# A change to a kernel

A Trainium2 kernel in Tile for eight cores. Each change is traced through the code before it is run; then its result is given, and at the end why.

## The inputs

From the reference program:

~~~python
D_MODEL = 1024
BATCH = 1
SEQ = 2048
DEPTH = 1
D_MIX = D_MODEL
SB_HEADS = 8
SB_HEAD_DIM = 64
SB_WIDTH = SB_HEADS * SB_HEAD_DIM
DF_HEADS = 4
DF_HEAD_DIM = 64
DF_V_DIM = 2 * DF_HEAD_DIM
DF_QK_WIDTH = DF_HEADS * 2 * DF_HEAD_DIM
DF_WIDTH = DF_HEADS * DF_V_DIM
IN_COLS = 4 * SB_WIDTH + 2 * DF_QK_WIDTH + 2 * DF_WIDTH
BLOCK_Q = 128
EPS = 1e-6
kernel_name = "hybrid_stickbreak_diffattn_adaln_block"
_drawn_inputs = setup_float32
def setup_float32(seed: int = 0) -> dict:
    key = jax.random.key(0)
    ks = jax.random.split(key, 16)
    f32 = jnp.float32
    d = D_MODEL
    return {
        "x": jax.random.normal(ks[0], (BATCH, SEQ, d), f32),
        "c": jax.random.normal(ks[1], (BATCH, d), f32),
        "norm_g": 1.0 + 0.02 * jax.random.normal(ks[2], (DEPTH, d), f32),
        "w_ada": 0.5 * d ** -0.5 * jax.random.normal(ks[3], (DEPTH, d, 3 * d), f32),
        "b_ada": 0.01 * jax.random.normal(ks[4], (DEPTH, 3 * d), f32),
        "w_in": d ** -0.5 * jax.random.normal(ks[5], (DEPTH, d, IN_COLS), f32),
        "q_norm_g": 1.0 + 0.02 * jax.random.normal(ks[6], (DEPTH, DF_HEAD_DIM), f32),
        "k_norm_g": 1.0 + 0.02 * jax.random.normal(ks[7], (DEPTH, DF_HEAD_DIM), f32),
        "lambda_q1": 0.1 * jax.random.normal(ks[8], (DEPTH, DF_HEAD_DIM), f32),
        "lambda_k1": 0.1 * jax.random.normal(ks[9], (DEPTH, DF_HEAD_DIM), f32),
        "lambda_q2": 0.1 * jax.random.normal(ks[10], (DEPTH, DF_HEAD_DIM), f32),
        "lambda_k2": 0.1 * jax.random.normal(ks[11], (DEPTH, DF_HEAD_DIM), f32),
        "subln_g": 1.0 + 0.02 * jax.random.normal(ks[12], (DEPTH, DF_V_DIM), f32),
        "w_out": D_MIX ** -0.5 * jax.random.normal(ks[13], (DEPTH, D_MIX, d), f32),
    }
def setup_float32(seed=0):
    import zlib
    import numpy as np
    out = dict(_drawn_inputs(seed))
    spreads = {}
    factors = {'norm_g': 6.337,
     'b_ada': 6.082,
     'q_norm_g': 8.0,
     'k_norm_g': 8.0,
     'lambda_q1': 5.718,
     'lambda_k1': 64.0,
     'lambda_q2': 64.0,
     'subln_g': 36.298,
     'lambda_k2': 8.0}
    for name, (base, spread) in spreads.items():
        noise = np.random.default_rng([zlib.crc32(name.encode()), seed]).standard_normal(out[name].shape)
        drawn = base * np.exp(spread * noise) if base else spread * noise
        out[name] = __import__('jax').numpy.asarray(drawn.astype(out[name].dtype))
    for name, factor in factors.items():
        out[name] = (out[name] * factor).astype(out[name].dtype)
    return out
def setup_inputs():
    return {k: jnp.asarray(v).astype(jnp.bfloat16) for k, v in setup_float32(0).items()}
~~~

## The kernel

This version passes the check below.

~~~python
import itertools
import math
import ml_dtypes
import numpy as np
import concourse.bass as bass
from concourse import mybir
from concourse.libnrt import TRN2_NUM_CORES_PER_NODE, PhysicalAddress, get_dma_mask_from_physical, logical_to_physical_core_id
AF = mybir.ActivationFunctionType
OP = mybir.AluOpType
AX = mybir.AxisListType
BF = mybir.dt.bfloat16
FH = mybir.dt.float16
F32 = mybir.dt.float32
ALL = ("core_a", "core_b", "hbm")
GROUPS = [list(range(8))]
NEG = -1.0e30
EPS = 1e-6
LAM_INIT = 0.8 - 0.6 * math.exp(0.0)
NW = 512
C_SQ, C_SK, C_DQ, C_DK, C_SV, C_SG, C_DG, C_DV = 0, 64, 128, 192, 256, 320, 384, 448
def input_shard_spec():
    return {"w_ada": (None, None, ALL), "b_ada": (None, ALL)}
def _tables():
    i = np.arange(128)
    r, c = i[:, None], i[None, :]
    ident = (r == c).astype(np.float32)
    m_gt = np.where(r > c, NEG, 0.0)
    m_lt = np.where(c > r, NEG, 0.0)
    zero = np.zeros((128, 128))
    bft = np.stack([ident, m_gt, zero, zero, zero, m_lt, np.where(r >= c, -NEG, 0.0)], 1).astype(ml_dtypes.bfloat16)
    before = (r < c).astype(np.float32)
    tri = (r >= c).astype(np.float32)
    dmat = (r == c - 1).astype(np.float32) - ident
    edge = ((r == 127) & (c == 0)).astype(np.float32)
    shift = (r == c - 1).astype(np.float32)
    cpat = np.where(c < 16, 1.0, np.where((c == 16) & (r == 127), 1.0, 0.0))
    fht = np.stack([ident, tri, 0.5 * dmat, 0.5 * edge, 0.5 * shift, cpat, before], 1).astype(np.float16)
    s = np.arange(2048)
    slope = np.stack([(2.0 ** (-2.0 * (core // 2 + 1))) * s for core in range(8)]).astype(np.float16)
    parity = np.array([[1.0 - core % 2, core % 2] for core in range(8)], np.float32)
    return bft, fht, slope, parity
def kernel(tc, ins, outs):
    nc = tc.nc
    out = outs[0]
    x, w_in, w_out, w_ada = ins["x"], ins["w_in"], ins["w_out"], ins["w_ada"]
    bft_np, fht_np, slope_np, par_np = _tables()
    bft_d = nc.inline_tensor(bft_np, name="tab_bf")
    fht_d = nc.inline_tensor(fht_np, name="tab_fh")
    slope_d = nc.inline_tensor(slope_np, name="tab_slope")
    par_d = nc.inline_tensor(par_np, name="tab_par")
    mm = nc.tensor.matmul
    ET = mybir.EngineType
    with (
        tc.sbuf_pool(name="const", bufs=1) as cp,
        tc.sbuf_pool(name="work", bufs=2) as wp,
        tc.sbuf_pool(name="work4", bufs=6) as wp4,
        tc.psum_pool(name="big", bufs=6) as pb,
        tc.psum_pool(name="acc", bufs=1) as pa,
        tc.manual_schedule(engines={ET.Activation, ET.PE, ET.DVE, ET.Pool}),
    ):
        pid = nc.sync.partition_id()
        pid2, pidm = pid // 2, pid % 2
        def big(dtype=F32, shape=(128, 512)):
            return pb.tile(list(shape), dtype, tag="big", name="big")
        pre = tc.sbuf_pool(name="pre", bufs=1)
        pp = pre.__enter__()
        bft = cp.tile([128, 7, 128], BF, name="bft")
        fht = cp.tile([128, 7, 128], FH, name="fht")
        xo = pp.tile([128, 2, 1024], BF, name="xo")
        wa = pp.tile([128, 8, 384], BF, name="wa")
        W = pp.tile([128, 8, NW], BF, name="W")
        cT = cp.tile([128, 8], BF, name="cT")
        ba = cp.tile([128, 3], BF, name="ba")
        ng = cp.tile([128, 8], BF, name="ng")
        w3 = w_in[0, :, :].rearrange("(k p) c -> p k c", p=128)
        def load_x(h, eng, p):
            for c in (2 * h, 2 * h + 1):
                eng.dma_start(out=xo[(c % 2) * 64 : (c % 2) * 64 + 64, h, :], in_=x[0, bass.ds(p * 64 + c * 512, 64), :])
        wa3 = w_ada[0, :, :].rearrange("(k p) c -> p k c", p=128)
        nc.scalar.dma_start(out=wa[:, 0:4, :], in_=wa3[:, 0:4, :])
        load_x(0, nc.sync, pid)
        nc.sync.dma_start(out=wa[:, 4:8, :], in_=wa3[:, 4:8, :])
        nc.scalar.dma_start(out=cT[:], in_=ins["c"][0, :].rearrange("(k p) -> p k", p=128), allow_slow_non_contiguous=True)
        nc.scalar.dma_start(out=ba[:], in_=ins["b_ada"][0, :].rearrange("(k p) -> p k", p=128), allow_slow_non_contiguous=True)
        nc.scalar.dma_start(out=fht[:, 0, :], in_=fht_d[:, 0, :])
        for c0, src in ((C_SQ, 0), (C_SK, 512), (C_DQ, 2048), (C_DK, 2560)):
            nc.sync.dma_start(out=W[:, :, c0 : c0 + 64], in_=w3[:, :, bass.ds(pid * 64 + src, 64)])
        nc.sync.dma_start(out=ng[:], in_=ins["norm_g"][0, :].rearrange("(k p) -> p k", p=128), allow_slow_non_contiguous=True)
        apid = nc.scalar.partition_id()
        apid2, apidm = apid // 2, apid % 2
        def second_loads():
            for t in (xo[0:1, 1, 0:1], xo[64:65, 1, 0:1], W[0:1, 0, 256:512], fht[0:1, 1, 0:1], bft[0:1, 0, 0:1]):
                nc.vector.memset(t, 0.0)
            load_x(1, nc.sync, pid)
            for c0, src in ((C_SV, 1024), (C_SG, 1536), (C_DV, 3072), (C_DG, 3584)):
                nc.sync.dma_start(out=W[:, :, c0 : c0 + 64], in_=w3[:, :, bass.ds(pid * 64 + src, 64)])
            nc.sync.dma_start(out=fht[:, 1:7, :], in_=fht_d[:, 1:7, :])
            nc.sync.dma_start(out=bft[:], in_=bft_d[:])
        QA = cp.tile([128, 2048], FH, name="QA")
        KA = cp.tile([128, 2048], FH, name="KA")
        qkT = cp.tile([128, 2, 2048], FH, name="qkT")
        qT, kT = qkT[:, 0, :], qkT[:, 1, :]
        phalf = cp.tile([128, 8], F32, name="phalf")
        nc.vector.memset(phalf[:], -0.5)
        warm = cp.tile([128, 1], F32, name="warm")
        nc.scalar.activation(warm[:], phalf[:, 0:1], AF.Square)
        gq = cp.tile([64, 2], BF, name="gq")
        nc.sync.dma_start(out=gq[:, 0:1], in_=ins["q_norm_g"][0, :].unsqueeze(1))
        nc.sync.dma_start(out=gq[:, 1:2], in_=ins["k_norm_g"][0, :].unsqueeze(1))
        lamv = cp.tile([128, 4, 64], BF, name="lamv")
        for i, n in enumerate(("lambda_q1", "lambda_k1", "lambda_q2", "lambda_k2")):
            nc.sync.dma_start(out=lamv[:, i, :], in_=ins[n][0:1, :].broadcast_to([128, 64]))
        for t in (KA, QA):
            nc.vector.memset(t[64:128, :], 0.0)
        Y = cp.tile([128, 16, NW], FH, name="Y")
        Vt = cp.tile([128, 16, 130], FH, name="Vt")
        nc.vector.memset(Vt[:, :, 128:130], 1.0)
        onf = cp.tile([128, 128], F32, name="onf")
        nc.vector.memset(onf[:], 1.0)
        nc.vector.memset(KA[96:97, :], 1.0)
        subg = cp.tile([128, 64], BF, name="subg")
        nc.sync.dma_start(out=subg[:], in_=ins["subln_g"][0:1, bass.ds(pidm * 64, 64)].broadcast_to([128, 64]))
        par = cp.tile([128, 2], F32, name="par")
        nc.sync.dma_start(out=par[:], in_=par_d[bass.ds(pid, 1), :].broadcast_to([128, 2]))
        ident, m_gt, p_ge = bft[:, 0, :], bft[:, 1, :], bft[:, 6, :]
        m_lt = bft[:, 2:6, :].rearrange("p a k -> p (a k)")
        identh, tri, dmat, edge, shift, cpat, before = (fht[:, i, :] for i in range(7))
        small = cp.tile([128, 3], F32, name="small")
        pm = big()
        for j in range(3):
            for k in range(8):
                mm(pm[:, j : j + 1], wa[:, k, j * 128 : (j + 1) * 128], cT[:, k : k + 1], start=k == 0, stop=k == 7)
        ss = cp.tile([128, 2], F32, name="ss")
        rr = cp.tile([128, 2], F32, name="rr")
        xs = pp.tile([128, 2, 1024], FH, name="xs")
        xTo = pp.tile([128, 4, 8, 64], FH, name="xTo")
        xT = [cp.tile([128, 8, 8, 64], FH, name=f"xT{c}") for c in range(4)]
        alls = cp.tile([128, 8, 3], F32, name="alls")
        ss2 = cp.tile([128, 2], F32, name="ss2")
        def prep_sq(h):
            sq = pp.tile([128, 1024], BF, name=f"sqx{h}")
            nc.scalar.activation(sq[:, 0:512], xo[:, h, 0:512], AF.Square, accum_out=ss[:, h : h + 1])
            nc.vector.scalar_tensor_tensor(sq[:, 512:], xo[:, h, 512:], 1.0, xo[:, h, 512:], OP.mult, OP.mult, accum_out=ss2[:, h : h + 1])
        def prep(h):
            nc.vector.tensor_tensor(ss[:, h : h + 1], ss[:, h : h + 1], ss2[:, h : h + 1], OP.add)
            nc.vector.tensor_scalar(ss[:, h : h + 1], ss[:, h : h + 1], 1.0 / 1024, EPS, OP.mult, OP.add)
            nc.gpsimd.tensor_tensor(rr[:, h : h + 1], ss[:, h : h + 1], phalf[:, 0:1], OP.pow)
        def prep_x(h):
            nc.vector.tensor_scalar_mul(xs[:, h, :], xo[:, h, :], rr[:, h : h + 1])
        def prep_t(h):
            for g, copy in ((0, nc.vector.tensor_copy), (4, nc.scalar.copy)):
                tp = big(FH, (128, 4, 128))
                for k in range(4):
                    nc.tensor.transpose(tp[:, k, :], xs[:, h, (g + k) * 128 : (g + k + 1) * 128], identh)
                copy(
                    xTo[:, 2 * h : 2 * h + 2, g : g + 4, :].rearrange("p t k s -> p k t s"),
                    tp[:].rearrange("p k (t s) -> p k t s", t=2),
                )
        ctx0 = tc.collective(replica_groups=GROUPS, shared_outs=[alls[:]] + [t[:] for t in xT], sems=6)
        cc = ctx0.__enter__()
        prep_sq(0)
        prep(0)
        prep_x(0)
        nc.vector.tensor_tensor(small[:], pm[:, 0:3], ba[:], OP.add)
        prep_t(0)
        idle = big()
        for k in range(6):
            mm(idle[:], identh, xs[:, 0, 0:512], start=True, stop=True)
        mod = cp.tile([128, 24], F32, name="mod")
        A = cp.tile([128, 8], F32, name="A")
        shb = pp.tile([128, 8, 128], FH, name="shb")
        Wp = cp.tile([128, 8, NW], FH, name="Wp")
        bias = cp.tile([128, NW], F32, name="bias")
        accn = [0]
        def acc_bank():
            accn[0] += 1
            return pa.tile([128, 512], F32, name="accA" if accn[0] % 2 else "accB")
        VG = (256, NW)
        bT = cp.tile([128, 1], F32, name="bT")
        def proj_sb(c, fill=(), half=None):
            ps = big()
            q0 = c * 512
            fill = list(fill)
            if half:
                fill = [lambda: None, half]
            for k in range(8):
                mm(ps[:], Wp[:, k, 0:128], xT[c][:, k, :, :].rearrange("p r s -> p (r s)"), start=k == 0, stop=k == 7)
                if k % 2 and fill:
                    fill.pop(0)()
            nc.scalar.activation(kT[0:64, q0 : q0 + 512], ps[64:128, :], AF.Identity, bias=bT[64:128, :])
            nc.scalar.activation(qT[0:64, q0 : q0 + 512], ps[0:64, :], AF.Identity, bias=bT[0:64, :], scale=0.125)
        def proj(b, part, fill=()):
            a, e = part
            c, i = b // 4, b % 4
            ps = acc_bank()
            fill = list(fill)
            for k in range(8):
                lt = xT[c][:, k, 2 * i : 2 * i + 2, :].rearrange("p r s -> p (r s)")
                mm(ps[:, 0 : e - a], lt, Wp[:, k, a:e], start=k == 0, stop=k == 7)
                if k % 2 and fill:
                    fill.pop(0)()
            nc.vector.tensor_tensor(Y[:, b, a:e], ps[:, 0 : e - a], bias[:, a:e], OP.add)
            for u in fill:
                u()
        def proj_d(c, hf, fill=()):
            ps = acc_bank()
            fill = list(fill)
            for i in range(2):
                for k in range(8):
                    lt = xT[c][:, k, 4 * hf + 2 * i : 4 * hf + 2 * i + 2, :].rearrange("p r s -> p (r s)")
                    mm(ps[:, i * 128 : i * 128 + 128], lt, Wp[:, k, C_DQ : C_DQ + 128], start=k == 0, stop=k == 7)
                    if k % 4 == 3 and fill:
                        fill.pop(0)()
            b = 4 * c + 2 * hf
            nc.vector.tensor_tensor(
                Y[:, b : b + 2, C_DQ : C_DQ + 128], ps[:, 0:256].rearrange("p (b d) -> p b d", b=2),
                bias[:, C_DQ : C_DQ + 128].unsqueeze(1).broadcast_to([128, 2, 128]), OP.add,
            )
            for u in fill:
                u()
        def fold_qk():
            pbias = big()
            for c0 in (C_DQ, C_DK):
                for k in range(8):
                    mm(pbias[:, c0 : c0 + 64], shb[:, k, :], W[:, k, c0 : c0 + 64], start=k == 0, stop=k == 7)
            for k in range(8):
                mm(pbias[:, 0:1], W[:, k, 0:128], shb[:, k, 0:1], start=k == 0, stop=k == 7)
            nc.vector.tensor_copy(bias[:, 128:256], pbias[:, 128:256])
            nc.vector.tensor_scalar_mul(bT[0:64, :], pbias[0:64, 0:1], 0.125)
            nc.vector.tensor_copy(bT[64:128, :], pbias[64:128, 0:1])
        def scale_qk():
            for k in range(8):
                nc.vector.tensor_scalar_mul(Wp[:, k, 0:256], W[:, k, 0:256], A[:, k : k + 1])
        def scale_vg():
            for k in range(8):
                nc.vector.tensor_scalar_mul(Wp[:, k, 256:NW], W[:, k, 256:NW], A[:, k : k + 1])
        def fold_vg():
            pbias = big()
            for c0 in (C_SV, C_SG, C_DV, C_DG):
                for k in range(8):
                    mm(pbias[:, c0 - 256 : c0 - 192], shb[:, k, :], W[:, k, c0 : c0 + 64], start=k == 0, stop=k == 7)
            nc.scalar.copy(bias[:, 256:NW], pbias[:, 0:256])
        ns, yns = {}, {}
        gqk = cp.tile([64, 1], F32, name="gqk")
        def norms_a(c, hf):
            yq = Y[:, 4 * c + 2 * hf : 4 * c + 2 * hf + 2, C_DQ : C_DQ + 128]
            if hf == 0:
                ns[c] = wp.tile([128, 8], F32, name="s2n")
            sq = wp.tile([128, 2, 128], F32, name="sqn")
            nc.vector.tensor_tensor(sq[:], yq, yq, OP.mult)
            s1 = wp.tile([128, 4], F32, name="s1n")
            nc.vector.tensor_reduce(s1[:], sq[:].rearrange("p b (j d) -> p (b j) d", j=2), AX.X, OP.add)
            nc.vector.tensor_scalar(s1[:], s1[:], 1.0 / 64, EPS, OP.mult, OP.add)
            nc.gpsimd.tensor_tensor(ns[c][:, 4 * hf : 4 * hf + 4], s1[:], phalf[:, 0:4], OP.pow)
        def norms_b(c):
            bs = slice(4 * c, 4 * c + 4)
            yn = yns[c] = wp.tile([128, 4, 2, 64], FH, name="yn")
            nc.vector.tensor_tensor(
                yn[:], Y[:, bs, C_DQ : C_DQ + 128].rearrange("p b (j d) -> p b j d", j=2),
                ns[c][:].rearrange("p (b j) -> p b j", j=2).unsqueeze(3).broadcast_to([128, 4, 2, 64]), OP.mult,
            )
        def transposes(c):
            q0 = c * 512
            yn = yns[c]
            tp = big(FH, (128, 4, 128))
            for i in range(4):
                nc.tensor.transpose(tp[:, i, :], yn[:, i, :, :].rearrange("p j d -> p (j d)"), identh)
            tpf = tp[:].rearrange("p a s -> p (a s)")
            nc.scalar.copy(KA[0:64, q0 : q0 + 512], tpf[64:128, :])
            nc.vector.tensor_scalar_mul(QA[0:64, q0 : q0 + 512], tpf[0:64, :], gqk[:])
        def gather(c):
            cc.remote_dma_broadcast_einops(xT[c][:], xTo[:, c, :, :], remote_sem=cc.sems[c], repeat="R p k s -> S p k R s")
        cc.remote_dma_broadcast_einops(alls[:], small[:], remote_sem=cc.sems[4], repeat="R p f -> S p R f")
        for k, sem in ((0, cc.sems[0]), (4, cc.sems[5])):
            cc.remote_dma_broadcast_einops(xT[0][:, k : k + 4], xTo[:, 0, k : k + 4, :], remote_sem=sem, repeat="R p k s -> S p k R s")
        cc.wait_inc(cc.sems[4], 16, acquire=[alls[:]])
        gather(1)
        for t in (qT, kT):
            nc.gpsimd.memset(t[64:128, :], 0.0)
        nc.gpsimd.memset(QA[64:65, :], 1.0)
        nc.sync.dma_start(out=KA[64:65, :], in_=slope_d[bass.ds(pid, 1), :])
        nc.vector.tensor_copy(mod[:].rearrange("p (r j) -> p r j", j=3), alls[:])
        second_loads()
        nc.vector.tensor_scalar_add(A[:], mod[:, 8:16], 1.0)
        nc.vector.tensor_tensor(A[:], A[:], ng[:], OP.mult)
        nc.scalar.copy(shb[:], mod[:, 0:8].unsqueeze(2).broadcast_to([128, 8, 128]))
        cc.wait_inc(cc.sems[0], 16, acquire=[xT[0][:, 0:4]])
        cc.wait_inc(cc.sems[5], 16, acquire=[xT[0][:, 4:8]])
        scale_qk()
        proj_sb(0, half=fold_qk)
        cc.wait_inc(cc.sems[1], 16, acquire=[xT[1][:]])
        proj_d(0, 0)
        proj_d(0, 1)
        prep_sq(1)
        nc.scalar.activation(warm[:], phalf[:, 0:1], AF.Softplus)
        prep(1)
        norms_a(0, 0)
        proj_d(1, 0)
        prep_x(1)
        proj_d(1, 1)
        norms_a(0, 1)
        nc.vector.scalar_tensor_tensor(gqk[:], gq[:, 0:1], 0.125, gq[:, 1:2], OP.mult, OP.mult)
        proj_sb(1)
        prep_t(1)
        gather(2)
        gather(3)
        scale_vg()
        fold_vg()
        norms_b(0)
        cc.wait_inc(cc.sems[2], 16, acquire=[xT[2][:]])
        cc.wait_inc(cc.sems[3], 16, acquire=[xT[3][:]])
        ctx0.__exit__(None, None, None)
        lp = cp.tile([128, 2, 64], F32, name="lp")
        ls = cp.tile([128, 2], F32, name="ls")
        subs = cp.tile([128, 64], F32, name="subs")
        def lam_sums():
            nc.vector.tensor_tensor(lp[:], lamv[:, 0::2, :], lamv[:, 1::2, :], OP.mult)
            nc.vector.tensor_reduce(ls[:], lp[:], AX.X, OP.add)
            nc.vector.tensor_scalar_min(ls[:], ls[:], 88.0)
            nc.vector.tensor_scalar_mul(subs[:], subg[:], 0.5 * (1.0 - LAM_INIT))
        le, lam, nlam, kap, fac, epsk, thr = (cp.tile([128, 2 - (n > 0)], F32, name=f"dc{n}") for n in range(7))
        def head_constants():
            nc.scalar.activation(le[:], ls[:], AF.Exp)
            v = nc.vector
            return [
                lambda: v.scalar_tensor_tensor(lam[:], le[:, 0:1], LAM_INIT, le[:, 1:2], OP.add, OP.subtract),
                lambda: v.tensor_scalar_mul(nlam[:], lam[:], -1.0),
                lambda: v.tensor_tensor(kap[:], lam[:], nlam[:], OP.max),
                lambda: v.tensor_scalar_max(kap[:], kap[:], 1.0),
                lambda: v.reciprocal(kap[:], kap[:]),
                lambda: v.scalar_tensor_tensor(fac[:], nlam[:], par[:, 1:2], par[:, 0:1], OP.mult, OP.add),
                lambda: v.tensor_tensor(fac[:], fac[:], kap[:], OP.mult),
                lambda: v.tensor_scalar(epsk[:], kap[:], kap[:], EPS, OP.mult, OP.mult),
                lambda: v.tensor_scalar_mul(thr[:], kap[:], 2.0**60),
                lambda: v.tensor_scalar_max(epsk[:], epsk[:], 1.0e-30),
                lambda: v.tensor_scalar(thr[:], thr[:], thr[:], 2.0, OP.mult, OP.mult),
            ]
        pre.__exit__(None, None, None)
        late = tc.sbuf_pool(name="late", bufs=1, reuse_waits="tile")
        lp_ = late.__enter__()
        wr = lp_.tile([128, 8, 512], BF, name="wr")
        xr = cp.tile([128, 4, 512], BF, name="xr")
        def late_loads():
            nc.scalar.dma_start(out=wr[:], in_=w_out[0, :, :].rearrange("(k p) c -> p k c", p=128)[:, :, bass.ds(apidm * 512, 512)])
            for c in range(4):
                nc.scalar.dma_start(out=xr[:, c, :], in_=x[0, bass.ds(apid2 * 128 + c * 512, 128), bass.ds(apidm * 512, 512)])
        dv = cp.tile([128, 16, 64], FH, name="dv")
        Gs = [cp.tile([128, 4, 128], FH, name=f"Gs{i}") for i in range(2)]
        send = [lp_.tile([128, 4, 2, 256], FH, name=f"send{i}") for i in range(2)]
        sd_f = {c: send[c % 2][:].rearrange("p j t f -> p (j t f)") for c in (2, 3)}
        send_d = {c: t[:, 0:1536].rearrange("p (j t f) -> p j t f", t=2, f=192) for c, t in sd_f.items()}
        send_s = {c: t[:, 1536:2048].rearrange("p (j t f) -> p j t f", t=2, f=64) for c, t in sd_f.items()}
        sps = [cp.tile([128, 1280 + 2048 * c], FH, name=f"sp{c}") for c in range(4)]
        recv = [xT[2 + c // 2][:, 4 * (c % 2) : 4 * (c % 2) + 4, :, :].rearrange("p a k s -> p (a k s)").rearrange("p (r f) -> p r f", f=256) for c in range(4)]
        recv_f = {c: recv[c].rearrange("p r f -> p (r f)") for c in (2, 3)}
        recv_d = {c: t[:, 0:1536].rearrange("p (r f) -> p r f", f=192) for c, t in recv_f.items()}
        recv_s = [t[:, 1536:2048].rearrange("p (r f) -> p r f", f=64) for t in (recv_f[3], recv_f[2])]
        recv_s.insert(1, cp.tile([128, 8, 64], FH, name="recv_s")[:])
        slots = [xT[0][:].rearrange("p r k s -> p (r k s)"), qkT[:].rearrange("p a s -> p (a s)")]
        slots += [Wp[:].rearrange("p k c -> p (k c)"), xT[1][:].rearrange("p r k s -> p (r k s)")]
        full = [t.rearrange("p (r f) -> p r f", r=8).bitcast(BF) for t in slots]
        vals = [xT[0], cp.tile([128, 8, 8, 64], FH, name="vals")]
        def sp_view(c, i):
            f = max(0, i - 4 * c)
            base = i * 512 if f == 0 else 4 * c * 512 + sum(512 - 128 * g for g in range(f))
            return sps[c][:, base : base + 512 - 128 * f], f
        def vdiff(c):
            pd = big()
            for i in range(4):
                b = 4 * c + i
                o = pd[:, i * 64 : i * 64 + 64]
                mm(o, dmat, Y[:, b, C_SV : C_SV + 64], start=True, stop=b == 0)
                if b > 0:
                    mm(o, edge, Y[:, b - 1, C_SV : C_SV + 64], start=False, stop=True)
            nc.scalar.copy(dv[:, 4 * c : 4 * c + 4, :], pd[:, 0:256].rearrange("p (b d) -> p b d", d=64))
        def scores(c, i, lhs, rhs, kk, mask):
            f = max(0, i - 4 * c)
            ps = big()
            masked = mask is not None and i >= 4 * c
            mm(ps[:, 128 * f : 512], lhs[0:kk, i * 128 : i * 128 + 128], rhs[0:kk, c * 512 + 128 * f : c * 512 + 512], start=True, stop=not masked)
            if masked:
                mm(ps[:, 128 * f : 128 * f + 128], ident, mask, start=False, stop=True)
            return ps, f
        def sp_unit(c, i):
            ps, f = scores(c, i, kT, qT, 128, None)
            sp = sp_view(c, i)[0]
            nc.scalar.activation(sp, ps[:, 128 * f : 512], AF.Softplus)
            if i >= 4 * c:
                nc.gpsimd.tensor_tensor(sp[:, 0:128], sp[:, 0:128], before, OP.mult)
        def max_units(c):
            mx = wp.tile([128, 4, 4], F32, name="mx")
            units = []
            def unit(i, t):
                b = 4 * c + i
                nk = (b + 1) * 128
                s0 = t * 512
                w = min(512, nk - s0)
                last = s0 + w == nk
                ps = big()
                mm(ps[:, 0:w], QA[0:96, b * 128 : b * 128 + 128], KA[0:96, s0 : s0 + w], start=True, stop=True)
                if last:
                    sc = wp.tile([128, 512], BF, name="sc", bufs=1)
                    nc.vector.tensor_tensor_reduce(sc[:, 0:w], ps[:, 0:w], m_lt[:, 512 - w : 512], 1.0, -3.0e38, OP.add, OP.max, mx[:, i, t : t + 1])
                else:
                    nc.vector.tensor_reduce(mx[:, i, t : t + 1], ps[:, 0:w], AX.X, OP.max)
            negm = wp.tile([128, 4], FH, name="negm")
            def fin_a():
                m1 = wp.tile([128, 4], F32, name="m1")
                nc.vector.tensor_reduce(m1[:], mx[:, :, 0 : c + 1], AX.X, OP.max)
                nc.vector.tensor_scalar_mul(negm[:], m1[:], -1.0)
            def fin_b():
                pr = big()
                for i in range(4):
                    mm(pr[:, i * 128 : i * 128 + 128], negm[:, i : i + 1].broadcast_to([128, 128]), identh, start=True, stop=True)
                nc.scalar.copy(QA[96:97, c * 512 : c * 512 + 512], pr[96:97, :])
            for i in range(4):
                for t in range(c + 1):
                    units.append(lambda i=i, t=t: unit(i, t))
            return units, fin_a, fin_b
        def fill_units(c):
            sp = [lambda i=i: sp_unit(c, i) for i in range(4 * c + 3, -1, -1)]
            mxu, fin_a, fin_b = max_units(c)
            carry = lambda: (after(1, carry_a, c), after(2, carry_b, c))
            fin = lambda: (fin_a(), after(1, fin_b))
            return sp, mxu, carry, (fin if c < 2 else (fin_a, fin_b))
        def mix_units(a, b):
            return [u for p in itertools.zip_longest(a, b) for u in p if u]
        Wo = lp_.tile([128, 8, 512], FH, name="Wo")
        dg = lp_.tile([128, 4, 128], F32, name="dg")
        gb = lp_.tile([128, 512], F32, name="gb")
        def gate_a():
            gsel = cp.tile([128, 4], F32, name="gsel")
            nc.vector.tensor_scalar_mul(gsel[:], mod[:, 16:20], par[:, 0:1])
            nc.vector.scalar_tensor_tensor(gsel[:], mod[:, 20:24], par[:, 1:2], gsel[:], OP.mult, OP.add)
            for k in range(4):
                nc.vector.tensor_scalar_mul(dg[:, k, :], ident, gsel[:, k : k + 1])
        def gate_b():
            pg = big()
            for k in range(4):
                mm(pg[:, k * 128 : k * 128 + 128], onf[:], dg[:, k, :], start=True, stop=True)
            nc.scalar.copy(gb[:], pg[:])
        def gate_c(k):
            nc.gpsimd.tensor_tensor(Wo[:, k, :], wr[:, k, :], gb[:], OP.mult)
        def run(n):
            for u in queue[:n]:
                u()
            del queue[:n]
        carries = {}
        def carry_a(c):
            pr = big()
            for j in range(4):
                n = 4 * c + j + 1
                for i in range(n):
                    spv, f = sp_view(c, i)
                    mm(pr[:, j * 16 : j * 16 + n], spv[:, (j - f) * 128 : (j - f + 1) * 128], cpat[:, 16 - i : 16 - i + n], start=i == 0, stop=i == n - 1)
            w = 16 * c + 10
            rT = carries[c] = wp.tile([128, 58], FH, name="rT")
            pv = pr[:, 0:64].rearrange("p (j i) -> p i j", j=4)
            nc.vector.tensor_scalar_min(rT[:, 0 : w - 6].rearrange("p (i j) -> p i j", j=4), pv[:, 0 : 4 * c + 1, :], 60000.0)
            for f, o in ((1, w - 6), (2, w - 3), (3, w - 1)):
                nc.vector.tensor_scalar_min(rT[:, o : o + 4 - f], pv[:, 4 * c + f, f:4], 60000.0)
        def carry_b(c):
            w = 16 * c + 10
            tp = big(FH, (128, 128))
            nc.tensor.transpose(tp[0:w, :], carries[c][:, 0:w], identh)
            cr = wp.tile([58, 128], FH, name="cr")
            nc.vector.tensor_copy(cr[0:w, :], tp[0:w, :])
            nc.sync.dma_start(out=sps[c][127:128, :], in_=cr[0:w, :])
        queue, deferred = [], []
        def step(b, part, n=0):
            if part == "S":
                proj_sb(b, queue[:n])
            elif part in (0, 1):
                proj_d(b, part, queue[:n])
            else:
                proj(b, part, queue[:n])
            del queue[:n]
            for wait, u in list(deferred):
                if wait == 0:
                    u()
            deferred[:] = [(wait - 1, u) for wait, u in deferred if wait]
        def after(n, fn, *args):
            deferred.append((n, lambda: fn(*args)))
        def share_values(b0, cc, sem):
            h = b0 // 8
            vh = send[h][:].rearrange("p j t f -> p (j t f)")[:, 0:512]
            rv = vals[h][:].rearrange("p k r s -> p (k r s)").rearrange("p (r f) -> p r f", r=8)
            nc.vector.tensor_copy(vh.rearrange("p (b d) -> p b d", d=64), Y[:, b0 : b0 + 8, C_DV : C_DV + 64])
            inc = cc.remote_dma_broadcast_einops(rv, vh, remote_sem=sem, repeat="R p f -> S p R f")
            cc.wait_inc(sem, inc, acquire=[rv])
            for t in range(2):
                nc.sync.dma_start(
                    out=Vt[:, b0 : b0 + 8, t * 64 : t * 64 + 64],
                    in_=rv[:, bass.ds(pid2 * 2 + t, 1), :].rearrange("p o (b d) -> p (o b) d", d=64),
                )
        def share_first():
            with tc.collective(replica_groups=GROUPS, shared_outs=[vals[0][:]], sems=1) as cc:
                share_values(0, cc, cc.sems[0])
        sp0, mx0, carry0, fin0 = fill_units(0)
        sp1, mx1, carry1, fin1 = fill_units(1)
        queue.extend([sp0[0], lambda: transposes(0)] + sp0[1:] + mx0[:2])
        queue.extend([sp1[0], mx0[2], sp1[1], mx0[3], lambda: transposes(1), carry0, fin0])
        queue.extend(mix_units(sp1[2:], mx1[:4]) + [carry1])
        step(0, VG, 1)
        norms_a(1, 0)
        step(1, VG, 3)
        norms_a(1, 1)
        step(2, VG, 3)
        norms_b(1)
        step(3, VG, 3)
        after(0, vdiff, 0)
        late_loads()
        step(2, 0, 2)
        norms_a(2, 0)
        step(2, 1, 2)
        norms_a(2, 1)
        step(2, "S", 3)
        sp2, mx2, carry2, fin2 = fill_units(2)
        queue.extend(mix_units(sp2, mx1[4:]) + [carry2, fin1])
        step(4, VG, 3)
        norms_b(2)
        step(3, 0, 3)
        norms_a(3, 0)
        transposes(2)
        step(3, 1, 3)
        norms_a(3, 1)
        step(3, "S", 3)
        sp3, mx3, carry3, fin3 = fill_units(3)
        consts = []
        mx = mx2 + [fin2[0]] + mx3[:8]
        mxu = mx3[8:] + [fin3[0], fin3[1]]
        for j in range(16):
            queue.extend([sp3[j]] + mx[j * 5 // 4 : (j + 1) * 5 // 4])
        queue.extend([lambda: consts.extend(head_constants())] + mx[20:])
        step(5, VG, 4)
        gate_a()
        step(6, VG, 4)
        norms_b(3)
        step(7, VG, 4)
        gate_b()
        after(0, vdiff, 1)
        after(0, share_first)
        for k in range(8):
            after(k + 1, gate_c, k)
        step(8, VG, 4)
        transposes(3)
        for b in (9, 10, 11):
            step(b, VG, 4)
        after(0, vdiff, 2)
        lam_sums()
        for b in range(12, 16):
            step(b, VG, 4)
        lasts = [full[3]] + [full[3][:, :, h * 256 : h * 256 + 256] for h in range(2)]
        bufs = recv[0:2] + [recv_d[2], recv_d[3]] + recv_s + full[0:3] + [lasts[0][:, 0:4, :]] + [d[:, 4:8, :] for d in lasts[1:]] + [vals[1][:]]
        ctx1 = tc.collective(replica_groups=GROUPS, shared_outs=bufs, sems=14)
        cc = ctx1.__enter__()
        s_recv, s_full, s_vals = cc.sems[0:7], cc.sems[7:13], cc.sems[13]
        share_values(8, cc, s_vals)
        run(len(queue))
        while deferred:
            wait, u = deferred.pop(0)
            u()
        def gates(c):
            bs = slice(4 * c, 4 * c + 4)
            e = wp.tile([128, 4, 128], F32, name="e", bufs=1)
            nc.scalar.activation(e[:], Y[:, bs, C_SG : C_SG + 128], AF.Tanh, scale=0.5)
            nc.vector.scalar_tensor_tensor(Gs[c % 2][:], e[:], 1.0, Y[:, bs, C_SG : C_SG + 128], OP.add, OP.mult)
            dst = send_d[c][:, :, :, 128:192] if c > 1 else send[c % 2][:, :, :, 192:256]
            nc.gpsimd.tensor_tensor(
                dst, Gs[c % 2][:, :, 64:128].unsqueeze(2).broadcast_to([128, 4, 2, 64]),
                subs[:].unsqueeze(1).unsqueeze(1).broadcast_to([128, 4, 2, 64]), OP.mult,
            )
        def stage_a(kind, c, i):
            if kind == "d":
                psd, f = scores(c, i, KA, QA, 97, m_gt)
                P = wp4.tile([128, 512], FH, name="P")
                nc.scalar.activation(P[:, 128 * f : 512], psd[:, 128 * f : 512], AF.Exp)
                return P, f
            if kind == "t":
                h, ks = i
                pc = big()
                for e, k in enumerate(ks):
                    spv, f = sp_view(c, k)
                    j = max(2 * h, f)
                    o, w, diag = e * 256 + (j - 2 * h) * 128, (2 * h + 2 - j) * 128, k - 4 * c >= 2 * h
                    if e == 0:
                        lo = o
                    mm(pc[:, o : o + w], tri, spv[:, (j - f) * 128 : (j - f) * 128 + w], start=True, stop=not diag)
                    if diag:
                        mm(pc[:, o : o + 128], ident, p_ge, start=False, stop=True)
                Wt = wp4.tile([128, 512], FH, name="Wt")
                nc.scalar.activation(Wt[:, lo:512], pc[:, lo:512], AF.Exp, scale=-1.0)
                return Wt, 0
            spv, f = sp_view(c, i)
            pc = big()
            diag = i >= 4 * c
            mm(pc[:, 128 * f : 512], tri, spv, start=True, stop=not diag)
            if diag:
                mm(pc[:, 128 * f : 128 * f + 128], ident, p_ge, start=False, stop=True)
            Wt = wp4.tile([128, 512], FH, name="Wt")
            nc.scalar.activation(Wt[:, 128 * f : 512], pc[:, 128 * f : 512], AF.Exp, scale=-1.0)
            return Wt, f
        accs = {}
        def stage_b(kind, c, i, res):
            P, f = res
            if kind == "d" and i == 4 * c + 3:
                accs["A"] = pa.tile([128, 512], F32, name="accA")
                accs["B"] = pa.tile([128, 512], F32, name="accB")
                accs["sA"] = accs["sB"] = False
            accA, accB = accs["A"], accs["B"]
            def acc_mm(bank, o, lhsT, rhs):
                st = not accs["s" + bank]
                accs["s" + bank] = True
                mm(o, lhsT, rhs, start=st, stop=False, skip_group_check=True)
            if kind == "d":
                for j in range(f, 4):
                    o = accB[:, j * 129 : j * 129 + 129] if j < 3 else accA[:, 256:385]
                    acc_mm("B" if j < 3 else "A", o, P[:, j * 128 : j * 128 + 128], Vt[:, i, 0:129])
                return
            if kind == "t":
                h, ks = i
                bank = "BA"[h]
                if ks[0] == 4 * c + 2 * h + 1:
                    accs[bank] = pa.tile([128, 512], F32, name="acc" + bank)
                    accs["s" + bank] = False
                    acc = accs[bank]
                    for j in (2 * h, 2 * h + 1):
                        b = 4 * c + j
                        acc_mm(bank, acc[:, j * 64 : j * 64 + 64], shift, Y[:, b, C_SV : C_SV + 64])
                        acc_mm(bank, acc[:, j * 64 : j * 64 + 64], edge, Y[:, b - 1, C_SV : C_SV + 64])
                acc = accs[bank]
                for e, k in enumerate(ks):
                    for j in range(max(2 * h, k - 4 * c), 2 * h + 2):
                        o = e * 256 + (j - 2 * h) * 128
                        acc_mm(bank, acc[:, j * 64 : j * 64 + 64], P[:, o : o + 128], dv[:, k, :])
                return
            if i == 4 * c + 3:
                for j in range(4):
                    b = 4 * c + j
                    acc_mm("A", accA[:, j * 64 : j * 64 + 64], shift, Y[:, b, C_SV : C_SV + 64])
                    if b > 0:
                        acc_mm("A", accA[:, j * 64 : j * 64 + 64], edge, Y[:, b - 1, C_SV : C_SV + 64])
            for j in range(f, 4):
                acc_mm("A", accA[:, j * 64 : j * 64 + 64], P[:, j * 128 : j * 128 + 128], dv[:, i, :])
        def exchange(rv, sd, sem):
            inc = cc.remote_dma_broadcast_einops(rv, sd.rearrange("p j t f -> p (j t) f"), remote_sem=s_recv[sem], rearrange="R p S f -> S p R f")
            cc.wait_inc(s_recv[sem], inc, acquire=[rv])
        def finalize_d(c, dst, aA, aB):
            rs = wp.tile([128, 4], F32, name="rs")
            nc.vector.reciprocal(rs[:, 0:3], aB.rearrange("p (b d) -> p b d", d=129)[:, :, 128])
            nc.vector.reciprocal(rs[:, 3:4], aA[:, 128:129])
            nc.vector.tensor_scalar_mul(rs[:], rs[:], fac[:])
            for j in range(4):
                src = (aB[:, j * 129 : j * 129 + 128] if j < 3 else aA[:, 0:128]).unsqueeze(1).broadcast_to([128, 2, 128])
                nc.vector.tensor_scalar_mul(dst[:, j, :, :], src, rs[:, j : j + 1])
        def finalize_s(c, dst, aA):
            nc.gpsimd.tensor_tensor(
                dst, aA.rearrange("p (b d) -> p b d", d=64).unsqueeze(2).broadcast_to([128, 4, 2, 64]),
                Gs[c % 2][:, :, 0:64].unsqueeze(2).broadcast_to([128, 4, 2, 64]), OP.mult,
            )
        def finalize(c):
            sd = send[c % 2]
            aS = wp.tile([128, 772], F32, name="aS", bufs=1)
            nc.vector.tensor_copy(aS[:, 0:385], accs["A"][:, 0:385])
            nc.scalar.copy(aS[:, 385:772], accs["B"][:, 0:387])
            finalize_d(c, sd[:, :, :, 64:192], aS[:, 256:385], aS[:, 385:772])
            finalize_s(c, sd[:, :, :, 0:64], aS[:, 0:256])
            exchange(recv[c], sd[:], c)
        def last_d(c):
            aS = wp.tile([128, 772], F32, name="aS", bufs=1)
            nc.vector.tensor_copy(aS[:, 256:385], accs["A"][:, 256:385])
            aB = accs["B"][:, 0:387]
            if c == 3:
                nc.scalar.copy(aS[:, 385:772], aB)
                aB = aS[:, 385:772]
            finalize_d(c, send_d[c][:, :, :, 0:128], aS[:, 256:385], aB)
            exchange(recv_d[c], send_d[c], c)
        def last_s(c, h=0):
            js = slice(2 * h, 2 * h + 2) if c == 3 else slice(0, 4)
            n = js.stop - js.start
            acc = accs["BA"[h] if c == 3 else "A"]
            nc.vector.tensor_tensor(
                send_s[c][:, js], acc[:, js.start * 64 : js.stop * 64].rearrange("p (b d) -> p b d", d=64).unsqueeze(2).broadcast_to([128, n, 2, 64]),
                Gs[c % 2][:, js, 0:64].unsqueeze(2).broadcast_to([128, n, 2, 64]), OP.mult,
            )
            slot = h if c == 3 else 2
            exchange(recv_s[slot], send_s[c], 4 + slot)
        fins = [{} for _ in range(4)]
        def finish_norm(c):
            fin = fins[c]
            if c == 2:
                write(1, nc.scalar)
            if c > 1:
                ro = recv_d[c].rearrange("p (h j) f -> p h j f", j=2)
                rg = ro[:, :, :, 128:192]
            else:
                rv = recv[c].rearrange("p (h j) f -> p h j f", j=2)
                ro, rg = rv[:, :, :, 64:192], rv[:, :, :, 192:256]
                sbm = fin["sbm"] = wp.tile([128, 8, 64], FH, name="sbm", bufs=1)
                nc.vector.tensor_copy(sbm[:], recv[c][:, :, 0:64])
            o = wp.tile([128, 4, 128], F32, name="o", bufs=1)
            (nc.gpsimd if c < 1 else nc.vector).tensor_tensor(o[:], ro[:, :, 0, 0:128], ro[:, :, 1, 0:128], OP.add)
            fin["x"] = (o, rg)
        def finish_sq(c):
            fin = fins[c]
            o, rg = fin["x"]
            sq = wp.tile([128, 4, 128], F32, name="sq", bufs=1)
            s1 = wp.tile([128, 4], F32, name="s1")
            for i in range(4):
                nc.vector.scalar_tensor_tensor(sq[:, i, :], o[:, i, :], 1.0 / 128, o[:, i, :], OP.mult, OP.mult, accum_out=s1[:, i : i + 1])
            fin["x"] = (o, s1, rg)
        def finish_norm2(c):
            fin = fins[c]
            o, s1, rg = fin["x"]
            s2 = wp.tile([128, 4], F32, name="s2")
            nc.vector.tensor_scalar_add(s2[:], s1[:], epsk[:])
            s3 = wp.tile([128, 4], F32, name="s3")
            nc.gpsimd.tensor_tensor(s3[:], s2[:], phalf[:, 0:4], OP.pow)
            fin["y"] = (o, s1, s3, rg)
        def finish_mix(c):
            fin = fins[c]
            o, s1, s3, rg = fin["y"]
            nc.vector.scalar_tensor_tensor(s3[:], s1[:], thr[:], s3[:], OP.is_lt, OP.mult)
            mix = wp.tile([128, 4, 128], BF, name="mix", bufs=1)
            for i in range(4):
                nc.vector.scalar_tensor_tensor(
                    mix[:, i, :].rearrange("p (j d) -> p j d", j=2), o[:, i, :].rearrange("p (j d) -> p j d", j=2),
                    s3[:, i : i + 1], rg[:, i, :, :], OP.mult, OP.mult,
                )
            fin["mix"] = mix
        def finish_sb(c, h=0):
            fin = fins[c]
            tp = big(FH, (128, 4, 128))
            for i in range(4):
                sb = recv_s[h if c == 3 else 2] if c > 1 else fin["sbm"]
                nc.tensor.transpose(tp[:, i, :], sb[:, 2 * i : 2 * i + 2, :].rearrange("p j d -> p (j d)"), identh)
            mixT = wp.tile([128, 4, 128], FH, name="mixT", bufs=2)
            if h:
                nc.vector.tensor_copy(mixT[:, 0:2, :], tp[:, 0:2, :])
                nc.scalar.copy(mixT[:, 2:4, :], tp[:, 2:4, :])
            else:
                nc.vector.tensor_copy(mixT[:], tp[:])
            fin["T"] = mixT
        def finish_df(c):
            fin = fins[c]
            mix = fin["mix"]
            tpb = big(BF, (128, 4, 128))
            for i in range(4):
                nc.tensor.transpose(tpb[:, i, :], mix[:, i, :], ident)
            mixTb = wp.tile([128, 4, 128], BF, name="mixTb", bufs=1)
            nc.vector.tensor_copy(mixTb[:], tpb[:])
            fin["Tb"] = mixTb
        def out_sb(c, ks=range(4)):
            fin = fins[c]
            if ks[0] == 0:
                fin["po"] = big()
            for k in ks:
                mm(fin["po"][:], fin["T"][:, k, :], Wo[:, k, :], start=k == 0, stop=c > 1 and k == 3)
        def out_df(c):
            fin = fins[c]
            if c > 1:
                fin["po"] = big()
            for k in range(4):
                mm(fin["po"][:], fin["Tb"][:, k, :], Wo[:, k + 4, :], start=c > 1 and k == 0, stop=k == 3)
            if c > 1:
                xd = fin["xd"] = cp.tile([128, 512], F32, name=f"xd{c}")
                nc.vector.tensor_tensor(xd[:], fin["po"][:], xr[:, c, :], OP.add)
        node = TRN2_NUM_CORES_PER_NODE
        def route(arm):
            first = arm.logical % node - arm.logical % 8
            phys = [logical_to_physical_core_id(first + r, arm.node_id_4, trn_type="TRN2") for r in range(8)]
            masks = [get_dma_mask_from_physical(p, phys[0]) for p in phys]
            return arm.logical % 8, PhysicalAddress.from_phys(phys[0]), masks
        def to_rank0(pieces, ranks=range(8)):
            for arm in tc.SwitchCoreId([ET.Pool], n=4 * node):
                rank, pa, masks = route(arm)
                if rank in ranks:
                    for d, src, sem in pieces:
                        cc.remote_dma(d[:, rank, :], src, remote_sem=sem, pid=pa.pnc, routing_id=pa.rid, dma_engine_mask=masks[rank])
                for d, _, sem in pieces:
                    if rank == 0:
                        cc.wait_inc(sem, sum(masks[r].bit_count() for r in ranks), acquire=[d[:, ranks[0] : ranks[-1] + 1, :]])
        def last_a():
            fin = fins[3]
            res = wp.tile([128, 512], BF, name="res")
            nc.vector.tensor_tensor(res[:], fin["po"][:], fin["xd"][:], OP.add)
            to_rank0([(lasts[0], res[:], s_full[3])], range(4))
            nc.sync.dma_start(
                out=out[0, 1536:1792, :].rearrange("(j p) m -> p j m", p=128),
                in_=lasts[0][:, 0:4, :].rearrange("p (j t) f -> p j (t f)", t=2),
            )
        def last_b():
            fin = fins[3]
            pieces = []
            for h in range(2):
                cs = slice(h * 256, h * 256 + 256)
                po = big()
                for k in range(4):
                    mm(po[:, 0:256], fin["T"][:, k, :], Wo[:, k, cs], start=k == 0, stop=k == 3)
                res = wp.tile([128, 256], BF, name="resh")
                nc.vector.tensor_tensor(res[:], po[:, 0:256], fin["xd"][:, cs], OP.add)
                pieces.append((lasts[1 + h], res[:], s_full[4 + h]))
            to_rank0(pieces, range(4, 8))
            for h, d in enumerate(lasts[1:]):
                for t, eng in enumerate((nc.sync, nc.scalar)):
                    c0 = t * 512 + h * 256
                    eng.dma_start(
                        out=out[0, 1792:2048, c0 : c0 + 256].rearrange("(j p) f -> p j f", p=128),
                        in_=d[:, 4:8, :].rearrange("p (j t) f -> p j t f", t=2)[:, :, t, :],
                    )
        def finish_out(c):
            fin = fins[c]
            po = fin["po"]
            res = wp.tile([128, 512], BF, name="res")
            add = fin["xd"][:] if c > 1 else xr[:, c, :]
            nc.vector.tensor_tensor(res[:], po[:], add, OP.add)
            to_rank0([(full[c], res[:], s_full[c])])
            write(c)
        def write(c, eng=nc.sync):
            fl = full[c]
            eng.dma_start(
                out=out[0, c * 512 : c * 512 + 512, :].rearrange("(j p) m -> p j m", p=128),
                in_=fl.rearrange("p (j t) f -> p j (t f)", t=2),
            )
        order = [(k, c, i) for c in range(2) for i in range(4 * c + 3, -1, -1) for k in "ds"]
        order += [(k, c, i) for k, c in (("d", 3), ("d", 2), ("s", 2)) for i in range(4 * c + 3, -1, -1)]
        order += [("t", 3, (h, (i, i - 1))) for h in range(2) for i in range(13 + 2 * h, 0, -2)]
        LA = 4
        pend, later = {}, {}
        def at(m, fn, *args):
            later.setdefault(m, []).append(lambda: fn(*args))
        for n in range(len(order) + LA):
            if n < len(order):
                k, c, i = order[n]
                if mxu and n >= 4 and n % 2 == 0:
                    mxu.pop(0)()
                if n == 9:
                    fin2[1]()
                if n == 8:
                    carry_a(3)
                if n == 13:
                    carry_b(3)
                if n == 44:
                    vdiff(3)
                pend[n] = stage_a(k, c, i)
                for fn in consts[:2]:
                    fn()
                del consts[:2]
                if k == "d" and c < 2 and i == 4 * c + 1:
                    gates(c)
                if n in (30, 36):
                    gates(2 + (n == 36))
            m = n - LA
            if m >= 0:
                k, c, i = order[m]
                stage_b(k, c, i, pend.pop(m))
                if c < 2 and i == 0 and k == "s":
                    finalize(c)
                    steps = ((9, 11, 11, 12, 16, 18, 22, 23, 24), (12, 12, 12, 13, 16, 19, 22, 24, 25))[c]
                    fns = (finish_norm, finish_sq, finish_norm2, finish_sb, out_sb, finish_mix, finish_df, out_df, finish_out)
                    for t, fn in zip(steps, fns):
                        at(m + t, fn, c)
                if c > 1 and i == 0 and k == "d":
                    last_d(c)
                    steps = ((12, 12, 12, 16, 19, 20), (11, 11, 11, 15, 18, 20))[c - 2]
                    for t, fn in zip(steps, (finish_norm, finish_sq, finish_norm2, finish_mix, finish_df, out_df)):
                        at(m + t, fn, c)
                if k == "s" and c == 2 and i == 0:
                    last_s(2)
                    at(m + 9, finish_sb, 2)
                    for u in range(4):
                        at(m + 10 + u, out_sb, 2, (u,))
                    at(m + 14, finish_out, 2)
                if k == "t" and i[1][1] == 0:
                    last_s(3, i[0])
                for fn in later.pop(m, []):
                    fn()
        assert not later
        finish_sb(3)
        out_sb(3)
        last_a()
        finish_sb(3, 1)
        last_b()
        ctx1.__exit__(None, None, None)
        late.__exit__(None, None, None)
~~~

## The check

Each version is built for the chip and then run in the instruction-level simulator with its race detector on. The run must end, and the outputs must be finite and agree with the reference within bounds. A version can fail by a data race, a semaphore race, a deadlock, NaN or inf, wrong values, a read of memory that it has not written, or a refusal by the build. The simulator fills memory that was never written with NaN and refuses most reads of bytes that still belong to an earlier tile. Tile gives a tile its slot at its first write; tiles of one tag take their slots in the order in which the code first writes them, while other ready work may be reordered; a deadlock over slots is found when the kernel is built.

## Change 1, to the kernel above

~~~diff
--- before.py
+++ after.py
@@ -527,11 +527,10 @@
         step(3, "S", 3)
         sp3, mx3, carry3, fin3 = fill_units(3)
         consts = []
-        mx = mx2 + [fin2[0]] + mx3[:8]
-        mxu = mx3[8:] + [fin3[0], fin3[1]]
-        for j in range(16):
-            queue.extend([sp3[j]] + mx[j * 5 // 4 : (j + 1) * 5 // 4])
-        queue.extend([lambda: consts.extend(head_constants())] + mx[20:])
+        for j in range(0, 16, 2):
+            queue.extend(sp3[j : j + 2] + mx2[j // 2 : j // 2 + 1])
+        queue.extend([lambda: consts.extend(head_constants())] + mx2[8:] + [fin2[0]])
+        mxu = mx3 + [fin3[0], lambda: None, fin3[1]]
         step(5, VG, 4)
         gate_a()
         step(6, VG, 4)
@@ -670,7 +669,7 @@
             aS = wp.tile([128, 772], F32, name="aS", bufs=1)
             nc.vector.tensor_copy(aS[:, 256:385], accs["A"][:, 256:385])
             aB = accs["B"][:, 0:387]
-            if c == 3:
+            if c == 2:
                 nc.scalar.copy(aS[:, 385:772], aB)
                 aB = aS[:, 385:772]
             finalize_d(c, send_d[c][:, :, :, 0:128], aS[:, 256:385], aB)
@@ -823,7 +822,7 @@
                 in_=fl.rearrange("p (j t) f -> p j (t f)", t=2),
             )
         order = [(k, c, i) for c in range(2) for i in range(4 * c + 3, -1, -1) for k in "ds"]
-        order += [(k, c, i) for k, c in (("d", 3), ("d", 2), ("s", 2)) for i in range(4 * c + 3, -1, -1)]
+        order += [(k, c, i) for k, c in (("d", 2), ("d", 3), ("s", 2)) for i in range(4 * c + 3, -1, -1)]
         order += [("t", 3, (h, (i, i - 1))) for h in range(2) for i in range(13 + 2 * h, 0, -2)]
         LA = 4
         pend, later = {}, {}
@@ -832,7 +831,7 @@
         for n in range(len(order) + LA):
             if n < len(order):
                 k, c, i = order[n]
-                if mxu and n >= 4 and n % 2 == 0:
+                if mxu and n >= 6 and (n % 2 == 0 or n > 24):
                     mxu.pop(0)()
                 if n == 9:
                     fin2[1]()
@@ -848,8 +847,8 @@
                 del consts[:2]
                 if k == "d" and c < 2 and i == 4 * c + 1:
                     gates(c)
-                if n in (30, 36):
-                    gates(2 + (n == 36))
+                if n in (28, 42):
+                    gates(2 + (n == 42))
             m = n - LA
             if m >= 0:
                 k, c, i = order[m]
@@ -862,7 +861,7 @@
                         at(m + t, fn, c)
                 if c > 1 and i == 0 and k == "d":
                     last_d(c)
-                    steps = ((12, 12, 12, 16, 19, 20), (11, 11, 11, 15, 18, 20))[c - 2]
+                    steps = ((11, 11, 11, 15, 18, 20), (12, 12, 12, 16, 19, 20))[c - 2]
                     for t, fn in zip(steps, (finish_norm, finish_sq, finish_norm2, finish_mix, finish_df, out_df)):
                         at(m + t, fn, c)
                 if k == "s" and c == 2 and i == 0:
@@ -870,12 +869,12 @@
                     at(m + 9, finish_sb, 2)
                     for u in range(4):
                         at(m + 10 + u, out_sb, 2, (u,))
-                    at(m + 14, finish_out, 2)
                 if k == "t" and i[1][1] == 0:
                     last_s(3, i[0])
                 for fn in later.pop(m, []):
                     fn()
         assert not later
+        finish_out(2)
         finish_sb(3)
         out_sb(3)
         last_a()
~~~

### Trace

1. The diff, in order.
- Queue hunk: `sp3` goes two at a time with one `mx2` unit, then `head_constants`, `mx2[8:]`, `fin2[0]`. All 16 `mx3` units, `fin3[0]`, an empty slot and `fin3[1]` go to `mxu`. Touches tags `mx`, `negm`, `big` and `QA` row 96.
- `last_d`: the staging copy of `accB` into `aS` is now for c == 2.
- `order`: d2 before d3.
- `mxu` pop rule: n >= 6, even n or n > 24.
- `gates(2)` at n = 28, `gates(3)` at n = 42. Touches `Gs` and `send`.
- The finish offsets for c = 2 and 3 are swapped.
- `finish_out(2)` leaves the loop and comes after `assert not later`. Touches `fin["po"]`, `full[2]`, `s_full[2]`.

2. Queue count. The initial extends give 7 + 7 + 11 = 25 entries. Steps up to `step(2, "S", 3)` remove 17, leaving 8; then 16 + 2 are added for 26, and four steps of 3 leave 14. The new extend adds 24 + 1 + 4 + 1 = 30, so 44. Steps 5 to 15 remove 11 × 4 = 44, so `run(len(queue))` runs nothing. Is `lam_sums` before the Exp of `ls`? `head_constants` is index 38, consumed in step 14, and `lam_sums()` stands before step 12. Every Softplus unit now also precedes `ctx1.__enter__`, so the last `qT` and `kT` reads are before `full[1]` is handed over.

3. New positions in `order`. c = 0 takes 0..7, c = 1 takes 8..23, d2 24..35, d3 36..51, s2 52..63, t h=0 64..70, t h=1 71..78. Stage b trails by 4, and m runs to 78.

4. `mxu` pops. 19 entries: even n from 6 to 24 give 10, then n = 25..30 give the last six `mx3` units. `fin3[0]` is at n = 31, the empty slot at 32, `fin3[1]` at 33. Is `QA[96]` for c = 3 written before d3 reads 97 rows? The first such `stage_a` is at n = 36, after 33. For c = 2, `fin2[1]` is at n = 9 and the first read at 24. `mx3` takes the slot of `mx1`, whose reader `fin1` ran in the queue; `negm` for c = 3 takes that of c = 1, read by its own deferred `fin_b`. These hold.

5. PSUM accumulators. d2 allocates accA and accB at m = 24 and `last_d(2)` reads them at m = 35: `accs["A"]` columns 256:385 on Vector, `aB` through Scalar. d3 allocates again at m = 36, behind those reads through the one-slot tags. Does s2 at m = 52 add onto stale data in accA columns 0:256? d3's first accA matmul (i = 15, j = 3) has `start=True`; the PSUM page of the Trainium skill says this clears the whole bank's bits, and d3 writes only columns 256:385 there. So s2's first write with `start=False` overwrites. `last_d(3)` reads accB directly at m = 51, and accB is next allocated at m = 64 by t h=0. accA is reallocated at m = 71, after `last_s(2)` at 63. `aS[:, 385:772]` stays unwritten for c = 3, and nothing reads it there, since `aB` remains the PSUM slice.

6. Gates. `Gs[0]` is rewritten at n = 28; its last reader is `finalize(0)` at m = 7. `Gs[1]` is rewritten at n = 42; `finalize(1)` is at m = 23, or n = 27. `send_d[2]` gate columns exist before `last_d(2)` at n = 39, and `send_d[3]` before `last_d(3)` at n = 55. Both are in time.

7. Finish steps for c = 2. `last_d(2)` is at m = 35, so norm, sq and norm2 are at 46, mix 50, df 53, out_df 55. For c = 1, from m = 23: norm, sq, norm2 at 35, sb 36, out_sb 39, mix 42, df 45, out_df 47, finish_out 48. One-slot `o` was last read at 42 and is rewritten at 46; `mix` was read at 45 and is rewritten at 50; `mixTb` was read at 47 and is rewritten at 53. The scratch slots cause no cycle.

8. What else does `finish_norm(2)` do? It begins with `if c == 2:` and `write(1, nc.scalar)`. That DMA reads all of `full[1]`, which is `slots[1]`, the bytes of `qkT`. Who fills it? `finish_out(1)` does, by `to_rank0([(full[c], res[:], s_full[c])])`, where each of eight ranks writes `d[:, rank, :]` on rank 0, and rank 0 then runs `cc.wait_inc(sem, ..., acquire=[d[:, ...]])`. Formerly d2 ended at m = 51, so this write came at 63, behind the acquire at 48. Now it is at m = 46, two steps ahead of `finish_out(1)`.

9. Is anything ordering rank 0's early read against the peers' remote writes? `full[1]` is in `shared_outs` of `ctx1`, so peers may write it once the collective is open. A peer's `finish_out(1)` depends on `recv[1]`, which needs rank 0's `exchange(recv[1], ...)` at m = 23, before the read. Rank 0's send of `recv_d[2]` at m = 35 also precedes it. Nothing rank 0 sends after issuing the read at 46 is awaited by a peer before its write at 48. The wait on `s_full[1]` comes after the read in program order, so it does not protect it. Remote writes of ranks 1..7 and the scalar-queue DMA on `qkT` bytes are therefore unordered: a data race.

10. Would values also fail? The early write puts old q/k bytes into rows 512..1023, and `finish_out(1)` ends with its own `write(c)` of the same rows. If Tile orders the two writes to `out`, the final values recover. `qkT` is fully written (projections plus the memset of `t[64:128, :]`), so no unwritten bytes are read.

11. `finish_out(2)` at the end. `out_sb(2)` fills `po` at m = 73..76; the tile is held to the end, with only the stage at n = 78 asking for a `big` afterwards. `finish_sb(3)` comes later. `finish_sb(2)`'s `mixT` is read before then. Rank 0's Pool waits for peers' `full[2]`, whose inputs were all sent in earlier steps, so no cycle appears.

12. Weighing. Scheduling of gates, `mxu`, accumulators and slots holds. The one fault is the moved `write(1, nc.scalar)`, which reads a receive buffer before its acquire. No local engine order reaches the remote writers, so the race detector is expected to report it, ahead of any value comparison. Less likely is a pass through ordering inside the collective that the printed lines do not show.

Verdict before the run: it fails with a data race (chance of passing: 8 in 100).

### Result

The version failed with a data race.

~~~text
concourse.bass_interp.WorkerRaceCondition: Worker process crashed during simulation: 1 (exit code 1)
Worker 1 raised bass_rust.RaceCondition: Multi-core race on qkT_140: prior op issued by core 0, current op issued by core 2 (detected on core 0)
WRITE(qkT_140) without proper synchronization with prior op READ(qkT_140) that updates DMAHW3_88 to 96, but this WRITE only waited on DMAHW3_88 >= 80. The prior op is SDMA packets on HWDGE queue of Activation (qActDynamicHW) engines 0,1,2,3,4,5,6,7,8,9,10,11,12,13,14,15 (#9 on engine 0).
Prior Instruction I-2549 : ACT DMACopy wait:S[DMAHW3_88]>=80 out=[dt.bfloat16@out_set+524288:[[1024, 128], [131072, 4], [1, 1024]]] in=[dt.bfloat16@qkT_140_set:[[4096, 128], [1024, 4], [1, 1024]]] queue=qActDynamicHW mode=Copy oob_is_err=True cce_op=AluOpType.bypass single_packet=False ant_dge_precooked=True  update:S[DMAHW3_88]+=16 layer=timed_kernel
Current Instruction I-2593 :  PL RemoteDMAHostgenTriggerAnt wait:S[monotonic_255]>=R[Pool_monotonic_255_cnt] out=[dt.bfloat16@qkT_140_set+1024:[[4096, 128], [1, 512]]] in=[dt.bfloat16@res_2583_set:[[512, 128], [1, 512]]] local_sem_update=SyncUpdate(sync_type='semaphore', id=130, ant_name='DMAHOSTGEN3_88', update_mode='sem-add-imm', update_value=16, update_reg=None) dma_engine_masks=[65535] alu_ops=[0] n_srcs=[1] n_dsts=[1] dst_core_ids=[4] dst_routing_ids=[0] dst_write_sems=[102] dst_write_sem_names=['collective_1_88'] src_core_ids=[256] src_read_sems=[256] src_read_sem_names=['']  layer=timed [cut]
Prior Instruction Traceback:
File "kernel.py", line 875, in kernel
fn()
File "kernel.py", line 830, in <lambda>
later.setdefault(m, []).append(lambda: fn(*args))
File "kernel.py", line 691, in finish_norm
write(1, nc.scalar)
File "kernel.py", line 820, in write
eng.dma_start(
~~~

## Trying a fix

Steps 8 and 9 found it. Prior I-2549 is core 0's `write(1, nc.scalar)`, output offset 524288 (row 512), ending at `DMAHW3_88` 96; I-2593, core 2's remote write at +1024, is ordered only after 80. `finish_out(1)` already stores these rows, so the early duplicate can go.

~~~diff
--- before.py
+++ after.py
@@ -688,6 +688,4 @@
         def finish_norm(c):
             fin = fins[c]
-            if c == 2:
-                write(1, nc.scalar)
             if c > 1:
                 ro = recv_d[c].rearrange("p (h j) f -> p h j f", j=2)
~~~

No read of `qkT` is left between its last use in the queue and the peers' writes. The one remaining store of `full[1]` follows its `cc.wait_inc` with `acquire`, exactly as for chunk 0, so rows 512 to 1023 are still written. No tile, slot or semaphore is added. The remaining risk is a fault in the new order of d2, d3 or the late `finish_out(2)` that this race hid; steps 3 to 7 and 11 hold on recount. Chance of passing: 88 in 100.

The patched version passed the check.

The pass confirms that the duplicate store of rows 512..1023 was not needed and that the check finds no further fault behind it; it does not prove every hunk alone, and the patched version was not run on a chip. The patch cures the fault for the check and gives up only that copy. The forecast's "steps 3 to 7 and 11 hold on recount" is too broad: step 11's "Rank 0's Pool waits for peers' `full[2]`" is false, since the DMA in `write(2)` waits.

## Why change 1 failed

The deciding rule is a settled fact about the tools: `cc.wait_inc` makes this core's later accesses of the acquired buffer wait, not its earlier ones. A read issued earlier, once the collective is open, waits for none of the pushes, and nothing here makes a peer wait for that read. Before the change the same lines ran at m = 51 + 12 = 63, after the acquire at 48, which protected them.

On a chip. Only the checker objects to this; by the code and the pages no harm to the result on a chip follows (not run).

The trace in hindsight. Steps 8 and 9 decided it.

Step 11 is false in "Rank 0's Pool waits for peers' `full[2]`": by default `cc.wait_inc` executes nothing and holds no engine, so the later DMA out of `full[2]` in `write(c)` waits, not Pool.

Step 10's condition on the order of the two writes to `out` is met by Tile's tracking of writes to the same bytes, so the early copy is overwritten. The patched version has no early copy, so its run does not test this.

To carry over. When a reordering moves a stage that reads or writes a receive buffer, compare its new position with the `wait_inc` that acquires the buffer: only accesses issued after that call wait for the peers' pushes.
